# A change to a kernel

A Trainium2 kernel in Tile. Each change is traced through the code before it is run; then its result is given, and at the end why.

## The inputs

From the reference program:

~~~python
D_MODEL = 1024
BATCH = 1
SEQ = 512
DEPTH = 2
N_MEM = 256
HEAD_DIM = 64
N_MEM_HEADS = 4
MEM_WIDTH = N_MEM_HEADS * HEAD_DIM
CONV_WIDTH = D_MODEL - MEM_WIDTH
CONV_K = 3
N_Q_HEADS = CONV_WIDTH // HEAD_DIM
N_KV_HEADS = 4
GROUP = N_Q_HEADS // N_KV_HEADS
Q_WIDTH = N_Q_HEADS * HEAD_DIM
KV_WIDTH = N_KV_HEADS * HEAD_DIM
A_PROJ = 3 * CONV_WIDTH + MEM_WIDTH
B_PROJ = Q_WIDTH + MEM_WIDTH
WINDOW = 128
BLOCK = 128
REL_BUCKETS = 32
REL_MAX_DIST = 128
D_FF = ((8 * D_MODEL + 3 * 256 - 1) // (3 * 256)) * 256
N_A = DEPTH // 2
N_B = DEPTH - N_A
EPS = 1e-5
kernel_name = 'yoco_shortconv_swa_sink_hybrid'
_drawn_inputs = setup_inputs
def setup_inputs(seed: int = 0) -> dict:
    key = jax.random.key(seed)
    ks = jax.random.split(key, 20)
    def nrm(k, shape, scale):
        return jax.random.normal(k, shape, jnp.float32) * scale
    def gain(k, shape):
        return 1.0 + nrm(k, shape, 0.05)
    return {
        'x': nrm(ks[0], (BATCH, SEQ, D_MODEL), 1.0),
        'mem': nrm(ks[1], (BATCH, N_MEM, D_MODEL), 1.0),
        'norm_mix': gain(ks[2], (DEPTH, D_MODEL)),
        'norm_ffn': gain(ks[3], (DEPTH, D_MODEL)),
        'a_w_in': nrm(ks[4], (N_A, D_MODEL, A_PROJ), D_MODEL ** -0.5),
        'a_conv_w': nrm(ks[5], (N_A, CONV_K, CONV_WIDTH), CONV_K ** -0.5),
        'a_w_out': nrm(ks[6], (N_A, CONV_WIDTH + MEM_WIDTH, D_MODEL), (CONV_WIDTH + MEM_WIDTH) ** -0.5),
        'kv_norm': gain(ks[7], (D_MODEL,)),
        'w_kv': nrm(ks[8], (D_MODEL, 2 * KV_WIDTH), D_MODEL ** -0.5),
        'b_w_q': nrm(ks[9], (N_B, D_MODEL, B_PROJ), D_MODEL ** -0.5),
        'b_sinks': nrm(ks[10], (N_B, N_Q_HEADS), 0.5),
        'b_w_out': nrm(ks[11], (N_B, Q_WIDTH + MEM_WIDTH, D_MODEL), (Q_WIDTH + MEM_WIDTH) ** -0.5),
        'rel_bias': nrm(ks[12], (REL_BUCKETS, N_Q_HEADS), 0.5),
        'mem_norm': gain(ks[13], (D_MODEL,)),
        'w_mem_kv': nrm(ks[14], (DEPTH, D_MODEL, 2 * MEM_WIDTH), D_MODEL ** -0.5),
        'w_gate': nrm(ks[15], (DEPTH, D_MODEL, D_FF), D_MODEL ** -0.5),
        'w_up': nrm(ks[16], (DEPTH, D_MODEL, D_FF), D_MODEL ** -0.5),
        'w_down': nrm(ks[17], (DEPTH, D_FF, D_MODEL), D_FF ** -0.5),
        'final_norm': gain(ks[18], (D_MODEL,)),
    }
def setup_inputs(seed=0):
    import zlib
    import numpy as np
    out = dict(_drawn_inputs(seed))
    spreads = {}
    factors = {'kv_norm': 6.881, 'b_sinks': 8.0, 'mem_norm': 8.0}
    for name, (base, spread) in spreads.items():
        noise = np.random.default_rng([zlib.crc32(name.encode()), seed]).standard_normal(out[name].shape)
        drawn = base * np.exp(spread * noise) if base else spread * noise
        out[name] = __import__('jax').numpy.asarray(drawn.astype(out[name].dtype))
    for name, factor in factors.items():
        out[name] = (out[name] * factor).astype(out[name].dtype)
    return out
~~~

## The kernel

This version passes the check below.

~~~python
import math
from contextlib import ExitStack
import concourse.bass as bass
import concourse.tile as tile
from concourse import mybir
from concourse.masks import make_identity
from concourse._compat import with_exitstack
F32 = mybir.dt.float32
FR = mybir.dt.float32r
AF = mybir.ActivationFunctionType
ALU = mybir.AluOpType
AX = mybir.AxisListType
P = 128
D = 1024
S = 512
KD = D // P
N_MEM = 256
HD = 64
N_MEM_HEADS = 4
N_Q_HEADS = 12
N_KV_HEADS = 4
GROUP = N_Q_HEADS // N_KV_HEADS
CONV_WIDTH = 768
NCH = CONV_WIDTH // P
CONV_K = 3
WINDOW = 128
REL_BUCKETS = 32
REL_MAX_DIST = 128
D_FF = 2816
KF = D_FF // P
EPS = 1e-5
SCALE = HD ** -0.5
BIG = -1.0e30
NB = S // P
ORDER_A = (0, 1, 2, 6, 3, 7, 4, 5)
ORDER_B = (6, 7, 0, 1, 2, 3, 4, 5)
HEAD_STEPS, QUERY_STEPS, SOFTMAX_STEPS, SPLIT_STEPS = 2, 3, 7, 3
AHEAD = 2
WARM = 7
G_MIX0, G_MIX1, G_FFN0, G_FFN1, G_KV, G_MEM, G_FIN = (8 * i for i in range(7))
C_CONV = 56
C_SINK = C_CONV + NCH * CONV_K
N_SMALL = C_SINK + N_Q_HEADS
@with_exitstack
def yoco_kernel(ctx: ExitStack, tc: tile.TileContext, io: dict):
    nc = tc.nc
    const = ctx.enter_context(tc.tile_pool(name="const", bufs=1))
    slots = ctx.enter_context(tc.tile_pool(name="slots", bufs=6))
    wraw = ctx.enter_context(tc.tile_pool(name="wraw", bufs=2))
    wspl = ctx.enter_context(tc.tile_pool(name="wspl", bufs=3))
    tmp = ctx.enter_context(tc.tile_pool(name="tmp", bufs=3))
    psum = ctx.enter_context(tc.tile_pool(name="psum", bufs=8, space=bass.MemoryType.PSUM))
    def slot(name, dt=F32, n=S):
        t = slots.tile([P, S], dt, tag="s", name=name)
        return t if n == S else t[:, :n]
    def wide(name, dt=FR):
        return slots.tile([P, 2, S], dt, tag="d", name=name, bufs=31)
    def probs(name):
        t = slots.tile([P, 2, S], F32, tag="p", name=name, bufs=3)
        return t.rearrange("p a (b j) -> p (a b) j", j=256)
    def pair_of(name):
        t = wide(name)
        return t[:, 0, :], t[:, 1, :]
    def ps(name):
        return psum.tile([P, 512], F32, tag="ps", name=name)
    def mm3(out, w, x, first, last):
        nc.tensor.matmul(out, lhsT=w[0], rhs=x[0], start=first, stop=False)
        nc.tensor.matmul(out, lhsT=w[0], rhs=x[1], start=False, stop=False)
        nc.tensor.matmul(out, lhsT=w[1], rhs=x[0], start=False, stop=last)
    def split(src, hi, lo):
        nc.scalar.copy(out=hi, in_=src)
        nc.vector.tensor_tensor(out=lo, in0=src, in1=hi.bitcast(F32), op=ALU.subtract)
    def scaled_split(src, g, hi, lo):
        nc.scalar.activation(hi, src, AF.Copy, scale=g)
        nc.vector.scalar_tensor_tensor(out=lo, in0=src, scalar=g, in1=hi.bitcast(F32),
                                       op0=ALU.mult, op1=ALU.subtract)
        return hi, lo
    small = const.tile([P, N_SMALL], F32, name="small")
    nc.scalar.dma_start(out=small, in_=io["small"])
    ident = const.tile([P, P], F32, name="ident")
    make_identity(nc, ident)
    ones = const.tile([P, P], F32, name="ones")
    nc.vector.memset(ones, 1.0)
    mhalf = const.tile([P, 4], F32, name="mhalf")
    nc.vector.memset(mhalf, -0.5)
    loaded = const.tile([P, 1], F32, name="loaded")
    nc.scalar.activation(loaded, ones[:, 0:1], AF.Square)
    warm = ps("warm")
    for i in range(WARM):
        nc.tensor.matmul(warm[:, :P], lhsT=ones, rhs=ones, start=True, stop=True)
    def gain(c, k):
        return small[:, c + k:c + k + 1]
    def weight_order():
        def mem_kv(i):
            yield from (io["w_mem_k"][i, m] for m in range(2))
            yield from (io["w_mem_v"][i, c] for c in range(2))
        def out(w0, w1):
            yield from (w0[k] for k in range(4))
            yield from (w1[m] for m in range(4))
        def ffn(i):
            for f in range(KF):
                yield io["w_gate"][i, f]
                yield io["w_up"][i, f]
            for m in range(KD):
                for c in range(0, KF, 8):
                    yield io["w_down"][i, m][:, c * P:min(c + 8, KF) * P]
        yield from (io["a_w0"][k] for k in range(KD))
        yield from (io["a_w_in"][2 + i] for i in range(3))
        yield from (io["a_w_in"][5 + i] for i in range(3))
        yield from mem_kv(0)
        yield from (io["a_w_in"][i] for i in (0, 1, 8, 9, 10))
        yield from mem_kv(1)
        yield from (io["a_w_in"][i] for i in (11, 12, 13))
        yield from out(io["a_w_out0"], io["a_w_out"])
        yield from ffn(0)
        yield from (io["b_w_q"][NCH + m] for m in range(2))
        yield from (io["w_k"][m] for m in range(2))
        yield from (io["w_v"][c] for c in range(2))
        yield from (io["b_w_q"][m] for m in range(NCH))
        yield from out(io["b_w_out0"], io["b_w_out"])
        yield from ffn(1)
    def weight_stream():
        def load(n, src):
            w = src.shape[-1]
            raw = wraw.tile([P, D], F32, tag="raw", name=f"raw{n}")[:, :w]
            hi = wspl.tile([P, D], FR, tag="whi", name=f"whi{n}")[:, :w]
            lo = wspl.tile([P, D], FR, tag="wlo", name=f"wlo{n}")[:, :w]
            if n == 0:
                for c in range(0, w, 256):
                    nc.sync.dma_start(out=raw[:, c:c + 256], in_=src[:, c:c + 256])
                    split(raw[:, c:c + 256], hi[:, c:c + 256], lo[:, c:c + 256])
                return hi, lo
            nc.sync.dma_start(out=raw, in_=src)
            split(raw, hi, lo)
            return hi, lo
        ready = []
        for n, src in enumerate(weight_order()):
            ready.append(load(n, src))
            if len(ready) > AHEAD:
                yield ready.pop(0)
        yield from ready
    weights = weight_stream()
    def cols(w, k, n=P):
        return tuple(t[:, k * n:(k + 1) * n] for t in w)
    class Background:
        def __init__(self):
            self.now, self.items, self.heads, self.n, self.next_head = 0, [], [], 0, 0
        def after(self, steps, fn):
            self.n += 1
            self.items.append((self.now + steps, self.n, fn))
            self.items.sort(key=lambda i: i[:2])
        def tick(self):
            self.now += 1
            while self.items and self.items[0][0] <= self.now:
                self.items.pop(0)[2]()
            if self.heads and self.now >= max(self.next_head, self.heads[0][0]):
                self.next_head = max(self.next_head + HEAD_STEPS, self.now + HEAD_STEPS - 0.5)
                self.heads.pop(0)[1]()
        def until(self, done):
            while not done():
                self.tick()
    bg = Background()
    x = [const.tile([P, S], F32, name=f"x{k}") for k in range(KD)]
    class Norm:
        def __init__(self, name, n=S, split_last=False):
            self.name, self.n, self.ready, self.split_last = name, n, 0, split_last
            self.acc = tmp.tile([P, n], F32, tag=f"sqacc{n}", name=f"sqa_{name}", bufs=1)
            self.row = tmp.tile([P, n], F32, tag=f"rb{n}", name=f"rb_{name}", bufs=1)
            self.col = const.tile([P, 4], F32, name=f"rcol_{name}")
            self.parts, self.row_psum = {}, {}
        def add(self, src, k, t0=0, t1=None):
            t1 = self.n if t1 is None else t1
            if k == 0:
                nc.scalar.activation(self.acc, src, AF.Square)
                return
            sq = slot(f"sq_{self.name}{k}_{t0}", F32, t1 - t0)
            nc.scalar.activation(sq, src, AF.Square)
            if k < KD - 1 or not self.split_last:
                nc.gpsimd.tensor_tensor(out=self.acc, in0=self.acc, in1=sq, op=ALU.add)
            if k == KD - 1:
                self.parts[t0] = (sq, t1)
        def column(self, t0=0):
            sq, t1 = self.parts[t0]
            nt, name = (t1 - t0) // P, f"{self.name}{t0}"
            pss = ps(f"ss_{name}")
            for t in range(nt):
                parts = (self.acc[:, t0:t1], sq) if self.split_last else (self.acc[:, t0:t1],)
                for i, a in enumerate(parts):
                    nc.tensor.matmul(pss[:, t:t + 1], lhsT=a[:, t * P:(t + 1) * P], rhs=ones[:, 0:1],
                                     start=i == 0, stop=i == len(parts) - 1)
            r = self.col[:, t0 // P:t1 // P]
            nc.vector.tensor_scalar(out=r, in0=pss[:, :nt], scalar1=1.0 / D, scalar2=EPS,
                                    op0=ALU.mult, op1=ALU.add)
            self.last = nc.gpsimd.tensor_tensor(out=r, in0=r, in1=mhalf[:, :nt], op=ALU.pow).ins
        def finish(self, t0=0, copied=True):
            t1 = self.parts[t0][1]
            pb = ps(f"rb_{self.name}{t0}")[:, :t1 - t0]
            for t in range(t0, t1, P):
                nc.tensor.transpose(out=pb[:, t - t0:t - t0 + P], in_=self.col[:, t // P:t // P + 1].broadcast_to([P, P]),
                                    identity=ident)
            self.row_psum[t0] = pb
            if copied:
                nc.scalar.copy(out=self.row[:, t0:t1], in_=pb)
            self.ready = t1
        def later(self, first, second, t0=0):
            bg.after(first, lambda: self.column(t0))
            bg.after(second, lambda: self.finish(t0))
    def project(xg, name, nk=KD):
        acc = ps(f"p_{name}")
        for k in range(nk):
            if k % 8 == 0:
                w = next(weights)
            mm3(acc, cols(w, k % 8), xg[k], k == 0, k == nk - 1)
            if k % 2 == 1:
                bg.tick()
        return acc
    def times_r(acc, norm, name, scale=None):
        bg.until(lambda: norm.ready == S)
        t = slot(name)
        if scale is None:
            nc.vector.tensor_tensor(out=t, in0=acc, in1=norm.row, op=ALU.mult)
        else:
            nc.vector.scalar_tensor_tensor(out=t, in0=acc, scalar=scale, in1=norm.row, op0=ALU.mult, op1=ALU.mult)
        return t
    def stack_k(src, dst, n, off):
        for e in range(2):
            s_ = src[e * HD:(e + 1) * HD]
            d = dst[e]
            own = slice(e * HD, (e + 1) * HD)
            oth = slice((1 - e) * HD, (2 - e) * HD)
            nc.scalar.copy(out=d[own, 0, off:off + n], in_=s_)
            nc.scalar.copy(out=d[oth, 0, off:off + n], in_=s_)
            hi = d[own, 0, off:off + n].bitcast(F32)
            nc.vector.tensor_tensor(out=d[own, 1, off:off + n], in0=s_, in1=hi, op=ALU.subtract)
            nc.vector.tensor_tensor(out=d[oth, 1, off:off + n], in0=s_, in1=hi, op=ALU.subtract)
    def stack_q(t, name):
        out = pair_of(name)
        for e in range(2):
            q = out[e]
            own = slice(e * HD, (e + 1) * HD)
            oth = slice((1 - e) * HD, (2 - e) * HD)
            nc.scalar.copy(out=q[own], in_=t[own])
            nc.vector.tensor_tensor(out=q[oth], in0=t[own], in1=q[own].bitcast(F32), op=ALU.subtract)
        return out
    def stack_v(src, dst):
        vv = dst.rearrange("p (h two d) -> p h two d", two=2, d=HD)
        sv = src.rearrange("p (h d) -> p h d", d=HD)
        nc.scalar.copy(out=vv[:, :, 0, :], in_=sv)
        nc.vector.tensor_tensor(out=vv[:, :, 1, :], in0=sv, in1=vv[:, :, 0, :].bitcast(F32), op=ALU.subtract)
    def small_tile(name):
        return tmp.tile([P, NB], F32, tag=name.split("_")[0], name=name)
    def transposed(p, name, parts):
        out = []
        for c, part in enumerate(parts):
            n = len(part) * P
            pt = ps(f"pt_{name}_{c}")
            for i, piece in enumerate(part):
                nc.tensor.transpose(out=pt[:, i * P:(i + 1) * P], in_=piece, identity=ident)
            hi, lo = pair_of(f"pt_{name}_{c}")
            split(pt[:, :n], hi[:, :n], lo[:, :n])
            out.append((hi, lo))
        return out
    def gather(pv, pair, e, name):
        lo = slot(f"avlo_{name}")[:HD]
        nc.scalar.copy(out=lo, in_=pv[HD:P])
        nc.vector.tensor_tensor(out=pair[e * HD:(e + 1) * HD], in0=pv[0:HD], in1=lo, op=ALU.add)
    ycat = [None] * KD
    def finish_pair(k, pair, name):
        hi, lo = pair_of(f"yp_{name}")
        split(pair, hi, lo)
        ycat[k] = (hi, lo)
    def add_pair(k, head, name):
        state = {}
        def start(e):
            if e == 0:
                state["pair"] = slot(f"y_{name}")
            s2 = head(e, state["pair"])
            def second():
                s3 = s2()
                def third():
                    s3()
                    if e == 1:
                        finish_pair(k, state["pair"], name)
                bg.after(SPLIT_STEPS, third)
            bg.after(SOFTMAX_STEPS, second)
        bg.heads += [(bg.now + QUERY_STEPS, lambda e=e: start(e)) for e in range(2)]
    def mem_head(q, kst, vst, h, norm, pair, e, name):
        p = probs(f"pm_{name}")
        mx, neg, den, rs = (small_tile(f"{t}_{name}") for t in ("mx", "neg", "den", "rs"))
        lgs = []
        for c in range(2):
            lg = ps(f"lg_{name}_{c}")
            for b in range(2):
                qb = q[:, (2 * c + b) * P:(2 * c + b + 1) * P]
                for z in range(2):
                    nc.tensor.matmul(lg[:, b * 256:(b + 1) * 256], lhsT=qb, rhs=kst[:, z, :N_MEM],
                                     start=z == 0, stop=z == 1)
            lv = lg.rearrange("p (b j) -> p b j", j=256)
            lgs.append(lv)
            nc.vector.tensor_reduce(out=mx[:, 2 * c:2 * c + 2], in_=lv, axis=AX.X, op=ALU.max)
        nc.vector.tensor_scalar(out=rs, in0=norm.col, scalar1=SCALE, scalar2=None, op0=ALU.mult)
        nc.vector.scalar_tensor_tensor(out=neg, in0=mx, scalar=-1.0, in1=rs, op0=ALU.mult, op1=ALU.mult)
        for b in range(NB):
            nc.scalar.activation(p[:, b, :], lgs[b // 2][:, b % 2, :], AF.Exp, bias=neg[:, b:b + 1],
                                 scale=rs[:, b:b + 1], accum_out=den[:, b:b + 1])
        nc.vector.reciprocal(out=den, in_=den)
        nc.gpsimd.tensor_tensor(out=p, in0=p, in1=den.unsqueeze(2).broadcast_to([P, NB, 256]), op=ALU.mult)
        def second():
            pt = transposed(p, name, [[p[:, b, c * P:(c + 1) * P] for b in range(NB)] for c in range(2)])
            def third():
                pv = ps(f"pv_{name}")
                for c in range(2):
                    v = vst[c][:, h * P:(h + 1) * P]
                    for z in range(2):
                        nc.tensor.matmul(pv, lhsT=v, rhs=pt[c][z], start=c == 0 and z == 0, stop=c == 1 and z == 1)
                gather(pv, pair, e, name)
            return third
        return second
    memn = []
    nM = Norm("m", N_MEM)
    def mem_load():
        raws = []
        for c in range(2):
            m = wide(f"mem{c}", F32).rearrange("p a b -> p (a b)")
            nc.sync.dma_start(out=m, in_=io["memT"][c])
            raws += [m[:, k * N_MEM:(k + 1) * N_MEM] for k in range(4)]
        for k in range(KD):
            nM.add(raws[k], k)
        return raws
    def mem_scale():
        nM.finish()
        for k in range(KD):
            nc.vector.tensor_tensor(out=raws[k], in0=raws[k], in1=nM.row, op=ALU.mult)
            if k % 2 == 0:
                both = wide(f"memn{k}")
            part = both[:, k % 2, :]
            memn.append(scaled_split(raws[k], gain(G_MEM, k), part[:, :N_MEM], part[:, N_MEM:]))
    def mem_kv(i):
        kst = []
        for m in range(2):
            both = wide(f"mk{i}_{m}").rearrange("p a (z n) -> p a z n", z=2)
            kst += [both[:, e] for e in range(2)]
            w = next(weights)
            acc = ps(f"mk{i}_{m}")
            for k in range(KD):
                mm3(acc[:, :N_MEM], cols(w, k), memn[k], k == 0, k == KD - 1)
                if k == 3:
                    bg.tick()
            stack_k(acc[:, :N_MEM], kst[2 * m:2 * m + 2], N_MEM, 0)
            bg.tick()
        acc = [ps(f"mv{i}_{t}") for t in range(2)]
        for c in range(2):
            w = next(weights)
            for k in range(4):
                for t in range(2):
                    xk = tuple(q[:, t * P:(t + 1) * P] for q in memn[4 * c + k])
                    mm3(acc[t][:, :256], xk, cols(w, k, 256), c == 0 and k == 0, c == 1 and k == 3)
                if k % 2:
                    bg.tick()
        vst = pair_of(f"mvs{i}")
        for t in range(2):
            stack_v(acc[t][:, :256], vst[t])
        return kst, vst
    def add_mem_pair(q, kv, m, norm, name):
        def head(e, pair):
            h = 2 * m + e
            return mem_head(q[e], kv[0][h], kv[1], h, norm, pair, e, f"{name}{h}")
        add_pair(NCH + m, head, f"{name}_{m}")
    def conv(j, block):
        u = times_r(block(0), nA, f"u{j}")
        b = times_r(block(1), nA, f"b{j}")
        c = times_r(block(2), nA, f"c{j}")
        nc.gpsimd.tensor_tensor(out=u, in0=c, in1=u, op=ALU.mult)
        cw = C_CONV + j * CONV_K
        nc.scalar.activation(c, u, AF.Copy, scale=small[:, cw + 2:cw + 3])
        for i in (1, 2):
            nc.vector.scalar_tensor_tensor(out=c[:, i:], in0=u[:, :S - i], scalar=small[:, cw + 2 - i:cw + 3 - i],
                                           in1=c[:, i:], op0=ALU.mult, op1=ALU.add)
        nc.gpsimd.tensor_tensor(out=b, in0=b, in1=c, op=ALU.mult)
        hi, lo = pair_of(f"yc{j}")
        split(b, hi, lo)
        ycat[j] = (hi, lo)
    def channels(j):
        conv(j, lambda i: project(xg, f"cv{j}_{i}"))
    xg = []
    nA = Norm("a")
    first = [ps(f"first{m}") for m in range(6)]
    for k in range(KD):
        nc.sync.dma_start(out=x[k], in_=io["xT"][k])
        hi, lo = pair_of(f"xa_{k}")
        if k == 0:
            nc.vector.tensor_scalar(out=hi, in0=x[k], scalar1=gain(G_MIX0, k), scalar2=None, op0=ALU.mult)
            nc.vector.scalar_tensor_tensor(out=lo, in0=x[k], scalar=gain(G_MIX0, k), in1=hi.bitcast(F32),
                                           op0=ALU.mult, op1=ALU.subtract)
        else:
            scaled_split(x[k], gain(G_MIX0, k), hi, lo)
        xg.append((hi, lo))
        w = next(weights)
        for m in range(6):
            mm3(first[m], cols(w, m), xg[k], k == 0, k == KD - 1)
        nA.add(x[k], k)
    nA.later(2, 6)
    raws = mem_load()
    first_c2 = project(xg, "cv2_0")
    bg.until(lambda: nA.ready == S)
    for j in range(2):
        conv(j, lambda i: first[3 * j + i])
    bg.after(2, nM.column)
    bg.after(6, mem_scale)
    conv(2, lambda i: project(xg, f"cv2_{i}") if i else first_c2)
    channels(3)
    kv = mem_kv(0)
    for m in range(2):
        add_mem_pair(stack_q(project(xg, f"qa{m}"), f"qa{m}"), kv, m, nA, "ma")
    channels(4)
    mkv1 = mem_kv(1)
    channels(5)
    def residual(m, acc, norm, g, name):
        nc.vector.tensor_tensor(out=x[m], in0=acc, in1=x[m], op=ALU.add)
        xs = scaled_split(x[m], gain(g, m), *pair_of(f"{name}_{m}"))
        norm.add(x[m], m)
        return xs
    def out_proj(order, norm, g, name):
        acc = [ps(f"{name}{m}") for m in range(4)]
        for k in range(KD):
            if k % 2 == 0:
                w = next(weights)
            bg.until(lambda: ycat[order[k]] is not None)
            for m in range(4):
                mm3(acc[m], cols(w, 4 * (k % 2) + m), ycat[order[k]], k == 0, k == KD - 1)
                if m % 2:
                    bg.tick()
        xg = [residual(m, acc[m], norm, g, f"x{name}") for m in range(4)]
        y = [ycat[k] for k in order]
        for m in range(4, KD):
            xg.append(residual(m, project(y, f"{name}{m}"), norm, g, f"x{name}"))
        norm.later(4, 8)
        return xg
    def ffn_up(i, xg, norm):
        h = []
        for f in range(KF):
            pg = project(xg, f"g{i}_{f}")
            if f == 0:
                pu = project(xg, f"u{i}_{f}")
            t = times_r(pg, norm, f"fg{i}_{f}")
            nc.scalar.activation(t, t, AF.Silu)
            if f > 0:
                pu = project(xg, f"u{i}_{f}")
            u = times_r(pu, norm, f"fu{i}_{f}")
            nc.gpsimd.tensor_tensor(out=u, in0=t, in1=u, op=ALU.mult)
            hi, lo = pair_of(f"h{i}_{f}")
            split(u, hi, lo)
            h.append((hi, lo))
        return h
    def ffn_down(i, h, norm, g):
        return [residual(m, project(h, f"d{i}_{m}", KF), norm, g, f"xd{i}") for m in range(KD)]
    nF = Norm("fa")
    xg = out_proj(ORDER_A, nF, G_FFN0, "oa")
    h = ffn_up(0, xg, nF)
    nB = Norm("b")
    xg = ffn_down(0, h, nB, G_MIX1)
    nB.later(3, 6)
    xkv = []
    for k in range(KD):
        bg.after(1 + k, lambda k=k: xkv.append(scaled_split(x[k], gain(G_KV, k), *pair_of(f"xkv_{k}"))))
    NR = 383
    onehot = slots.tile([P, 256], F32, tag="bias", name="onehot", bufs=2)[:REL_BUCKETS, :WINDOW]
    nc.scalar.dma_start(out=onehot, in_=io["onehot"])
    rel = const.tile([REL_BUCKETS, N_Q_HEADS], F32, name="rel")
    nc.scalar.dma_start(out=rel, in_=io["rel_bias"])
    pr = ps("prel")
    nc.tensor.matmul(pr[:N_Q_HEADS, :WINDOW], lhsT=rel, rhs=onehot, start=True, stop=True)
    relv = const.tile([N_Q_HEADS, NR + 1], F32, name="relv")
    nc.gpsimd.memset(relv, BIG)
    nc.vector.tensor_copy(out=relv[:, P:P + WINDOW], in_=pr[:N_Q_HEADS, :WINDOW])
    drel = tc.dram_tile([N_Q_HEADS, NR + 1], F32, name="drel")
    nc.scalar.dma_start(out=drel, in_=relv)
    PITCH = N_Q_HEADS * (NR + 1)
    drep = tc.dram_tile([P, PITCH], F32, name="drep")
    nc.scalar.dma_start(out=drep, in_=drel.rearrange("h n -> (h n)").unsqueeze(0).broadcast_to([P, PITCH]))
    def bias_tile(h):
        t = slots.tile([P, 256], F32, tag="bias", name=f"bias{h}", bufs=2)
        src = bass.AP(tensor=drep.tensor, offset=drep.offset + h * (NR + 1) + P - 1, ap=[[PITCH - 1, P], [1, 256]])
        nc.scalar.dma_start(out=t, in_=src)
        return t
    ycat[:] = [None] * KD
    for m in range(2):
        add_mem_pair(stack_q(project(xg, f"qmb{m}"), f"qmb{m}"), mkv1, m, nB, "mb")
    bg.until(lambda: len(xkv) == KD)
    kst, vst = [], []
    def keys(m):
        kst.extend(wide(f"k_{2 * m + e}") for e in range(2))
        t = times_r(project(xkv, f"k{m}"), nB, f"kf{m}")
        stack_k(t, kst[2 * m:], S, 0)
    def values():
        acc = [ps(f"v{t}") for t in range(NB)]
        for c in range(2):
            w = next(weights)
            for k in range(4):
                for t in range(NB):
                    xk = tuple(q[:, t * P:(t + 1) * P] for q in xkv[4 * c + k])
                    mm3(acc[t][:, :256], xk, cols(w, k, 256), c == 0 and k == 0, c == 1 and k == 3)
                if (c, k) != (1, 3):
                    bg.tick()
        vst.extend(t for c in range(2) for t in pair_of(f"vs{c}"))
        for t in range(NB):
            f = slot(f"vf{t}", F32, 256)
            nc.scalar.activation(f, acc[t][:, :256], AF.Copy, scale=nB.col[:, t:t + 1])
            stack_v(f, vst[t])
        bg.tick()
    def swa_head(q, h, pair, e):
        g = h // GROUP
        bias = bias_tile(h)
        sink = small[:, C_SINK + h:C_SINK + h + 1]
        p = probs(f"ps_{h}")
        mx, neg, den, es = (small_tile(f"{t}_s{h}") for t in ("mx", "neg", "den", "es"))
        lgs = [ps(f"lgs_{h}_{c}").rearrange("p (b j) -> p b j", j=256) for c in range(2)]
        first = lambda n: P if n == 0 else 0
        for n in range(NB):
            j0 = first(n)
            for z in range(2):
                nc.tensor.matmul(lgs[n // 2][:, n % 2, j0:], lhsT=q[:, n * P:(n + 1) * P],
                                 rhs=kst[g][:, z, (n - 1) * P + j0:(n + 1) * P], start=z == 0, stop=z == 1)
        for n in range(NB):
            j0 = first(n)
            nc.vector.tensor_tensor_reduce(out=p[:, n, j0:], in0=lgs[n // 2][:, n % 2, j0:], in1=bias[:, j0:], scale=1.0,
                                           scalar=sink, op0=ALU.add, op1=ALU.max, accum_out=mx[:, n:n + 1])
        nc.vector.tensor_scalar(out=neg, in0=mx, scalar1=-1.0, scalar2=None, op0=ALU.mult)
        for b in range(NB):
            own = p[:, b, P if b == 0 else 0:]
            nc.scalar.activation(own, own, AF.Exp, bias=neg[:, b:b + 1], accum_out=den[:, b:b + 1])
        nc.scalar.activation(es, neg, AF.Exp, bias=sink)
        nc.vector.tensor_tensor(out=den, in0=den, in1=es, op=ALU.add)
        nc.vector.reciprocal(out=den, in_=den)
        nc.gpsimd.tensor_tensor(out=p[:, 0, P:], in0=p[:, 0, P:], in1=den[:, 0:1].broadcast_to([P, P]), op=ALU.mult)
        nc.gpsimd.tensor_tensor(out=p[:, 1:, :], in0=p[:, 1:, :],
                                in1=den[:, 1:].unsqueeze(2).broadcast_to([P, NB - 1, 256]), op=ALU.mult)
        def second():
            pieces = [[p[:, j, P:]] + ([p[:, j + 1, :P]] if j + 1 < NB else []) for j in range(NB)]
            pt = transposed(p, f"s{h}", [pieces[0] + pieces[1], pieces[2] + pieces[3]])
            def third():
                pv = ps(f"pvs_{h}")
                for i, (j, z) in enumerate(((0, 0), (0, 1), (2, 0), (2, 1), (1, 0), (1, 1), (3, 0), (3, 1))):
                    n = min(2, NB - j) * P
                    nc.tensor.matmul(pv[:, j * P:j * P + n], lhsT=vst[j][:, g * P:(g + 1) * P],
                                     rhs=pt[j // 2][z][:, (j % 2) * 256:(j % 2) * 256 + n], start=i == 0, stop=i == 7)
                gather(pv, pair, e, f"s{h}")
            return third
        return second
    def add_swa_pair(m, q):
        add_pair(m, lambda e, pair: swa_head(q[e], 2 * m + e, pair, e), f"s_{m}")
    for m in range(2):
        keys(m)
    values()
    for m in range(NCH):
        add_swa_pair(m, stack_q(times_r(project(xg, f"qb{m}"), nB, f"qf{m}", SCALE), f"qb{m}"))
    nF = Norm("fb")
    xg = out_proj(ORDER_B, nF, G_FFN1, "ob")
    h = ffn_up(1, xg, nF)
    nE = Norm("e", split_last=True)
    for m in range(KD - 1):
        acc = project(h, f"d1_{m}", KF)
        nc.vector.tensor_tensor(out=x[m], in0=acc, in1=x[m], op=ALU.add)
        nE.add(x[m], m)
    m, H = KD - 1, S // 2
    def output(t0, c):
        o = wide(f"o{c}_{t0}", F32).rearrange("p a (b j) -> p (a b) j", j=H)
        for i in range(4):
            k = 4 * c + i
            nc.vector.scalar_tensor_tensor(out=o[:, i], in0=x[k][:, t0:t0 + H], scalar=gain(G_FIN, k),
                                           in1=nE.row_psum[t0], op0=ALU.mult, op1=ALU.mult)
            if i % 2:
                nc.sync.dma_start(out=io["out"][k - 1:k + 1, :, t0:t0 + H].rearrange("k p t -> p k t"),
                                  in_=o[:, i - 1:i + 1])
    def behind(ins, fn, *args):
        with tc.issue_after(ins):
            fn(*args)
    acc = {t0: ps(f"d1_{m}_{t0}")[:, :H] for t0 in (0, H)}
    w = {0: next(weights)}
    def half(c, t0):
        for k in range(8 * c, min(8 * c + 8, KF)):
            mm3(acc[t0], cols(w[c], k % 8), tuple(a[:, t0:t0 + H] for a in h[k]), k == 0, k == KF - 1)
    def close(t0):
        nc.vector.tensor_tensor(out=x[m][:, t0:t0 + H], in0=acc[t0], in1=x[m][:, t0:t0 + H], op=ALU.add)
        nE.add(x[m][:, t0:t0 + H], m, t0, t0 + H)
        bg.after(1, lambda: nE.column(t0))
        bg.after(2, lambda: nE.finish(t0, copied=False))
        bg.after(2, lambda: output(t0, 0))
        bg.after(4, lambda: behind(nE.last, output, t0, 1))
    half(0, 0)
    half(0, H)
    w.update({c: next(weights) for c in (1, 2)})
    half(1, 0)
    half(2, 0)
    close(0)
    half(1, H)
    bg.tick()
    half(2, H)
    bg.tick()
    close(H)
    bg.until(lambda: not bg.items)
def _layout(inp):
    import numpy as np
    def blocks(w):
        k, m = w.shape
        return np.ascontiguousarray(w.reshape(k // P, P, m // P, P).transpose(2, 1, 0, 3).reshape(m // P, P, k))
    def rows(w, halves=2):
        k, m = w.shape
        return np.ascontiguousarray(
            w.reshape(halves, k // P // halves, P, m).transpose(0, 2, 1, 3).reshape(halves, P, k // P // halves * m))
    def out_blocks(w, order):
        w = w.reshape(KD, P, D)[list(order)]
        w0 = w[:, :, :D // 2].reshape(KD // 2, 2, P, D // 2).transpose(0, 2, 1, 3).reshape(KD // 2, P, D)
        return np.ascontiguousarray(w0), blocks(w[:, :, D // 2:].reshape(D, D // 2))
    def vec(g):
        return g.reshape(-1, P).T
    a = {n: np.asarray(v) for n, v in inp.items()}
    win = a["a_w_in"][0]
    part = lambda i, j: win[:, i * CONV_WIDTH + j * P:i * CONV_WIDTH + (j + 1) * P]
    first = np.concatenate([part(i, j) for j in range(2) for i in range(3)], axis=1)
    rest = np.concatenate([win[:, 3 * CONV_WIDTH:]] + [part(i, j) for j in range(2, NCH) for i in range(3)], axis=1)
    nm, nf = a["norm_mix"], a["norm_ffn"]
    conv = a["a_conv_w"][0].reshape(CONV_K, NCH, P).transpose(2, 1, 0).reshape(P, NCH * CONV_K)
    small = np.concatenate(
        [vec(g) for g in (nm[0], nm[1], nf[0], nf[1], a["kv_norm"], a["mem_norm"], a["final_norm"])]
        + [conv, np.broadcast_to(a["b_sinks"][0][None], (P, N_Q_HEADS))], axis=1)
    dist = WINDOW - 1 - np.arange(WINDOW)
    big = 16 + (np.log(np.maximum(dist, 1) / 16) / math.log(REL_MAX_DIST / 16) * 16).astype(np.int32)
    bucket = np.where(dist < 16, dist, np.minimum(big, REL_BUCKETS - 1))
    wa, wb = out_blocks(a["a_w_out"][0], ORDER_A), out_blocks(a["b_w_out"][0], ORDER_B)
    wkv, wm = a["w_kv"], a["w_mem_kv"]
    return {
        "xT": np.ascontiguousarray(a["x"][0].T.reshape(KD, P, S)),
        "memT": rows(a["mem"][0].T),
        "small": np.ascontiguousarray(small),
        "onehot": (np.arange(REL_BUCKETS)[:, None] == bucket[None]).astype(np.float32),
        "rel_bias": np.ascontiguousarray(a["rel_bias"]),
        "a_w0": np.ascontiguousarray(first.reshape(KD, P, 768)),
        "a_w_in": blocks(rest),
        "a_w_out0": wa[0],
        "a_w_out": wa[1],
        "b_w_q": blocks(a["b_w_q"][0]),
        "b_w_out0": wb[0],
        "b_w_out": wb[1],
        "w_k": blocks(wkv[:, :256]),
        "w_v": rows(wkv[:, 256:]),
        "w_mem_k": np.stack([blocks(wm[i][:, :256]) for i in range(2)]),
        "w_mem_v": np.stack([rows(wm[i][:, 256:]) for i in range(2)]),
        "w_gate": np.stack([blocks(a["w_gate"][i]) for i in range(2)]),
        "w_up": np.stack([blocks(a["w_up"][i]) for i in range(2)]),
        "w_down": np.stack([blocks(a["w_down"][i]) for i in range(2)]),
    }
def kernel(**inputs):
    import numpy as np
    import concourse.bacc as bacc
    from concourse.bass_utils import run_bass_kernel_spmd
    arrays = _layout(inputs)
    nc = bacc.Bacc("TRN2", target_bir_lowering=False, num_devices=1)
    io = {n: nc.dram_tensor(f"in_{n}", v.shape, mybir.dt.from_np(v.dtype), kind="ExternalInput").ap()
          for n, v in arrays.items()}
    io["out"] = nc.dram_tensor("out_T", (KD, P, S), F32, kind="ExternalOutput").ap()
    with tile.TileContext(nc) as tc:
        yoco_kernel(tc, io)
    r = run_bass_kernel_spmd(nc, [{f"in_{n}": v for n, v in arrays.items()}], core_ids=[0])
    out = np.asarray(r.results[0]["out_T"]).reshape(D, S)
    return np.ascontiguousarray(out.T)[None]
~~~

## The check

Each version is built for the chip and then run in the instruction-level simulator with its race detector on. The run must end, and the outputs must be finite and agree with the reference within bounds. A version can fail by a data race, a semaphore race, a deadlock, NaN or inf, wrong values, a read of memory that it has not written, or a refusal by the build. The simulator fills memory that was never written with NaN and refuses most reads of bytes that still belong to an earlier tile. Tile gives a tile its slot at its first write; tiles of one tag take their slots in the order in which the code first writes them, while other ready work may be reordered; a deadlock over slots is found when the kernel is built.

## Change 1, to the kernel above

~~~diff
--- before.py
+++ after.py
@@ -37,6 +37,10 @@
 HEAD_STEPS, QUERY_STEPS, SOFTMAX_STEPS, SPLIT_STEPS = 2, 3, 7, 3
 AHEAD = 2
 WARM = 7
+C2 = 0
+NA1 = 5
+NA2 = 6
+X_AFTER = {0: (1,), 1: (2, 3), 2: (4, 5), 3: (6, 7)}
 G_MIX0, G_MIX1, G_FFN0, G_FFN1, G_KV, G_MEM, G_FIN = (8 * i for i in range(7))
 C_CONV = 56
 C_SINK = C_CONV + NCH * CONV_K
@@ -134,11 +138,17 @@
             split(raw, hi, lo)
             return hi, lo
         ready = []
+        load_x(0)
         for n, src in enumerate(weight_order()):
             ready.append(load(n, src))
+            for k in X_AFTER.get(n, ()):
+                load_x(k)
             if len(ready) > AHEAD:
                 yield ready.pop(0)
         yield from ready
+    x = [const.tile([P, S], F32, name=f"x{k}") for k in range(KD)]
+    def load_x(k):
+        nc.sync.dma_start(out=x[k], in_=io["xT"][k])
     weights = weight_stream()
     def cols(w, k, n=P):
         return tuple(t[:, k * n:(k + 1) * n] for t in w)
@@ -160,7 +170,6 @@
             while not done():
                 self.tick()
     bg = Background()
-    x = [const.tile([P, S], F32, name=f"x{k}") for k in range(KD)]
     class Norm:
         def __init__(self, name, n=S, split_last=False):
             self.name, self.n, self.ready, self.split_last = name, n, 0, split_last
@@ -386,7 +395,7 @@
     nA = Norm("a")
     first = [ps(f"first{m}") for m in range(6)]
     for k in range(KD):
-        nc.sync.dma_start(out=x[k], in_=io["xT"][k])
+        w = next(weights)
         hi, lo = pair_of(f"xa_{k}")
         if k == 0:
             nc.vector.tensor_scalar(out=hi, in0=x[k], scalar1=gain(G_MIX0, k), scalar2=None, op0=ALU.mult)
@@ -395,16 +404,19 @@
         else:
             scaled_split(x[k], gain(G_MIX0, k), hi, lo)
         xg.append((hi, lo))
-        w = next(weights)
         for m in range(6):
             mm3(first[m], cols(w, m), xg[k], k == 0, k == KD - 1)
-        nA.add(x[k], k)
-    nA.later(2, 6)
+        for i in range(2 * k, min(2 * k + 2, KD)):
+            nA.add(x[i], i)
+        if k == NA1:
+            nA.column()
+        if k == NA2:
+            nA.finish()
     raws = mem_load()
-    first_c2 = project(xg, "cv2_0")
-    bg.until(lambda: nA.ready == S)
+    if C2: first_c2 = project(xg, "cv2_0")
     for j in range(2):
         conv(j, lambda i: first[3 * j + i])
+    if not C2: first_c2 = project(xg, "cv2_0")
     bg.after(2, nM.column)
     bg.after(6, mem_scale)
     conv(2, lambda i: project(xg, f"cv2_{i}") if i else first_c2)
~~~

### Trace

1. The diff, hunk by hunk.
 - Constants: `C2 = 0`, `NA1 = 5`, `NA2 = 6`, and `X_AFTER`, which maps weight number to x tiles.
 - `weight_stream`: `load_x(0)` goes before weight 0, and `load_x(k)` after weights 0 to 3. These are sync-queue DMAs into the const tiles `x0..x7`, [128,512] F32.
 - The `x` list moves above `weights = weight_stream()`, and the old definition after `bg` is removed.
 - First loop: `next(weights)` moves to the top and the x DMA leaves. `nA.add` runs for tiles 2k and 2k+1. `nA.column()` runs at k=5 and `nA.finish()` at k=6, each taking a PSUM tile of tag "ps". `nA.later(2, 6)` is gone.
 - After the loop: `bg.until(nA.ready)` is gone, and `first_c2 = project(...)` runs after `conv(0)` and `conv(1)`.

2. Names. Does the generator meet `x` or `load_x` before they exist? `weights = weight_stream()` only creates the generator; its body starts at the first `next(weights)`. By then `x = [const.tile(...)]` and `def load_x(k)` have both run, as locals of the enclosing kernel that the closure reads. `mm3` has its own parameter `x`, and no other helper rebinds the outer list. The `x` tiles keep their names, shape and pool. Closed by the position of both definitions.

3. Who writes x before each read? First `next(weights)`: x0, w0, x1, w1, x2, x3, w2, x4, x5. At that point `len(ready)` is 3 > 2 and w0 is yielded. Second `next`: w3, x6, x7, yielding w1. Reads at trip k=0 are x0 for the split and x0, x1 for `nA.add`, all loaded. Trip k=1 reads x1, x2, x3. Trip k=2 reads x2, x4, x5. Trip k=3 reads x3, x6, x7, written at the second `next`. For k=4 to 7 the range `range(2 * k, min(2 * k + 2, KD))` starts at 8 or more and is empty. All eight tiles are written exactly once, and each write is traced ahead of its reads. The dependencies are therefore read-after-write ones, and Tile makes the semaphores.

4. Do the weights still match? Before, `next(weights)` at trip k also gave weight k. The `conv(0)` and `conv(1)` blocks return `first[3 * j + i]` and take no weight, so `project(xg, "cv2_0")` still takes the ninth item, `a_w_in[2]`. `cv2_1` and `cv2_2` then take [3] and [4]. With `C2` 0 only the second assignment runs, before `conv(2, ...)` uses `first_c2`. Index order is unchanged.

5. Slots of the weight tiles. `wraw` has 2, `wspl` 3 per tag. In the first `next`, w2's raw needs w0's raw back, which follows w0's six copy/subtract pieces. Those depend on the w0 DMAs only. The traced sync order is x0, w0, x1, w1, x2, x3, w2, x4, x5; even if the w2 wait held x4 and x5 behind it, w0's splits need neither. `whi`/`wlo` for w0 to w2 fill the three slots. w3 at the second `next` needs w0's slots, released by the matmuls of trip 0. Those need x0 and w0, both already issued. At trip 7, w9 takes the slot of w6, whose matmuls belong to trip 6. Could ScalarE or VectorE close a cycle, since they are strict FIFO? At trip 0 the trace gives them the splits of w0, w1, w2 and only then the x0 work, and none of those splits reads x. No cycle forms.

6. The norm. `add` with k=0 squares straight into `acc`. For i=1..7 a `sq` slot of tag "s" is written by ScalarE and added by GpSimd. At i=7, in trip 3, `self.parts[0] = (sq, 512)`. `column()` at trip 5 finds `parts[0]`, with `split_last` False, so it reads `acc` alone after all seven adds. Is the sum complete? The adds are traced in trips 0 to 3, ahead of `column`, and the matmul's read of `acc` depends on the last of them. The `add` order 0..7 is the old order, so values are the same. `sq` slots rotate through 6; each is freed by its GpSimd add, which depends on nothing later.

7. PSUM. First-write order: warm, first0..5, then `ss_a0` at trip 5 and `rb_a0` at trip 6. That is 9 tiles on 8 slots. Warm's last access is the seventh warm-up matmul, before trip 0, so `rb_a0` can take its slot even with `ss_a0` and the six open groups live. Do the four `start=True` matmuls of `column` clear bits of an open first group? The Trainium skill's PSUM page limits the clear to the bank holding the output, on the written quadrants, and each tile here fills its own 2 KiB bank. The interleaving therefore leaves first0..5 accumulating. Inside `ss_a0` each column is a complete one-matmul group, and a later clear drops bits, not data. At `project(xg, "cv2_0")` a tenth tile is needed; `ss_a0` is free after VectorE's `tensor_scalar` and `rb_a0` after ScalarE's copy.

8. Can trip 6's transposes hang the PE queue? They wait on `col`, written by GpSimd's pow, after VectorE's read of `ss_a0`, after PE's column matmuls of trip 5. VectorE ahead of that read holds the trip-5 splits, up to w7. w7's `wlo` needs the matmuls of trip 4, already ahead on PE. GpSimd holds only the earlier adds and constant setup. Everything points backwards, so this closes.

9. The removed wait. `bg.until(lambda: nA.ready == S)` protected `times_r`, which has the same line itself. `finish` at trip 6 sets `self.ready = t1`, 512, so `conv(0)` passes at once rather than ticking for ever on an empty list. `nA.row` is written by the ScalarE copy in `finish` before its first read. `nA.col`, used later by `mem_head`, is written in `column`.

10. The background list. `project(xg, "cv2_0")` now ticks on no items. `nM.column` and `mem_scale` are still entered after it, due at 2 and 6 ticks. The projects cv2_1 and cv2_2 give 4 ticks each, so both run before `mem_kv(0)` reads `memn`. `raws` is bound by `mem_load()` before. `bg.now` starts lower than it did, but items and heads are stored relative to `now`.

11. Tag "s" across the moved project: sq_a1..7, sq_m1..7, then u0, b0, c0, u1, b1, c1. Six slots hold both convs once the squares are released. `cv2_0` itself writes no "s" tile, so the sequence is the old one. Tag "d": xa 8, mem 2, yc0, yc1 stay in the same order and far under 31. No tile grew.

12. Weighing. The riskiest new access is `nA.add(x[i], i)` for x up to 7 at trip 3, together with the early `nA.column()` at trip 5. The first is closed by `X_AFTER` entry `3: (6, 7)`, issued at the second `next`; the second by `self.parts[t0]`, set in trip 3. The next risk, the ninth PSUM tile, is closed by the finished warm tile. No fault remains, so the version is forecast to pass with unchanged arithmetic.

Verdict before the run: it passes the check (chance of passing: 95 in 100).

### Result

The version passed the check.

## Why change 1 passed

A near version read memory that it had not written, or went out of bounds:

~~~text
RuntimeError: Attempt to read data for sbuf tensor x6_100 (id: 17) accessed memory that's uninitialized
~~~

From that version to this one:

~~~diff
--- before.py
+++ after.py
@@ -38,4 +38,5 @@
 AHEAD = 2
 WARM = 7
+C2 = 0
 NA1 = 5
 NA2 = 6
@@ -406,7 +407,6 @@
         for m in range(6):
             mm3(first[m], cols(w, m), xg[k], k == 0, k == KD - 1)
-        if k == 0:
-            for i in range(KD):
-                nA.add(x[i], i)
+        for i in range(2 * k, min(2 * k + 2, KD)):
+            nA.add(x[i], i)
         if k == NA1:
             nA.column()
@@ -414,7 +414,8 @@
             nA.finish()
     raws = mem_load()
-    first_c2 = project(xg, "cv2_0")
+    if C2: first_c2 = project(xg, "cv2_0")
     for j in range(2):
         conv(j, lambda i: first[3 * j + i])
+    if not C2: first_c2 = project(xg, "cv2_0")
     bg.after(2, nM.column)
     bg.after(6, mem_scale)
~~~

The easiest place to break is the new coupling between the x loads and the reads of x, because `load_x(k)` now runs only inside the weight generator. With `AHEAD = 2`, the first `next(weights)` loads x0 by `load_x(0)`, w0 to w2 and, through `X_AFTER`, x1 to x5. Weight 3 and then x6 and x7 come only at the second `next(weights)`, at the top of trip 1.

The passing code adds squares with `for i in range(2 * k, min(2 * k + 2, KD))`, so x6 and x7 are first read in trip 3, after their DMAs are traced. The near version ran all eight `nA.add(x[i], i)` under `if k == 0`. At that point x6 had no DMA ahead of it in the program, and the message names exactly `x6_100` as uninitialized. The rule comes from the code's trace order and the message: a read traced before its write gets no dependency on that write.

The sum is still complete. The last add falls in trip 3, and `nA.column()` at `NA1 = 5` follows it. Its PSUM tile, and the one of `nA.finish()`, take the eighth slot and the slot freed by `warm`. The Trainium skill's PSUM page confines a `first_mm` clear to the bank written, so the six open groups keep their sums.

The trace in hindsight. The forecast was right. Step 3 decided it: it unrolled the generator, put x6 and x7 at the second `next`, and placed their first reads in trip 3. That is the boundary the near version crossed. Steps 6 to 9 closed the early norm: the sum is complete at trip 5, nine PSUM tiles fit eight slots because `warm` is finished, and `ready` is 512 before `conv(0)`. The pass settles the slot-cycle doubts of steps 5 and 8 for the build, and nothing about the chip. No step leaned on left-out lines.

To carry over. When loads move into a prefetching generator, unroll it `next` by `next` and check that each tile's DMA is traced before the first instruction that reads that tile, above all where one trip reads several tiles ahead.
